# A change to a kernel

A Trainium2 kernel in Tile. Each change is traced through the code before it is run; then its result is given, and at the end why.

## The inputs

From the reference program:

~~~python
D_MODEL = 1024
BATCH = 1
SEQ = 512
DEPTH = 1
H_A = 8
DQK_A = D_MODEL // 16
DV_A = D_MODEL // 8
QK_A = H_A * DQK_A
V_A = H_A * DV_A
CHUNK = 64
CONV_K = 4
H_B = 8
HD_B = D_MODEL // 8
W_B = H_B * HD_B
QBLK = 128
D_FF = 4 * D_MODEL
EPS = 1e-6
IN_SIZES = (QK_A, QK_A, V_A, V_A, H_A, H_A, W_B, W_B, W_B, D_MODEL, D_MODEL)
IN_COLS = sum(IN_SIZES)
kernel_name = "hybrid_mlstm_stickbreaking_block"
_drawn_inputs = setup_inputs
def setup_inputs(seed: int = 0) -> dict:
    key = jax.random.key(seed)
    ks = jax.random.split(key, 15)
    n = jax.random.normal
    f32 = jnp.float32
    x = n(ks[0], (BATCH, SEQ, D_MODEL), f32)
    norm_mix_g = 1.0 + 0.1 * n(ks[1], (DEPTH, D_MODEL), f32)
    w_in = n(ks[2], (DEPTH, D_MODEL, IN_COLS), f32) * D_MODEL ** -0.5
    b_if = jnp.concatenate([0.5 * n(ks[3], (DEPTH, H_A), f32),
                            3.0 + 0.5 * n(ks[4], (DEPTH, H_A), f32)], axis=-1)
    b_gate = 0.02 * n(ks[5], (DEPTH, 2 * D_MODEL), f32)
    conv_w = n(ks[6], (DEPTH, CONV_K, 2 * QK_A), f32) * CONV_K ** -0.5
    mlstm_norm_g = 1.0 + 0.1 * n(ks[7], (DEPTH, V_A), f32)
    sb_q_norm_g = 1.0 + 0.1 * n(ks[8], (DEPTH, HD_B), f32)
    sb_k_norm_g = 1.0 + 0.1 * n(ks[9], (DEPTH, HD_B), f32)
    w_out = n(ks[10], (DEPTH, D_MODEL, D_MODEL), f32) * D_MODEL ** -0.5
    norm_mlp_g = 1.0 + 0.1 * n(ks[11], (DEPTH, D_MODEL), f32)
    w_up = n(ks[12], (DEPTH, D_MODEL, D_FF), f32) * D_MODEL ** -0.5
    w_down = n(ks[13], (DEPTH, D_FF, D_MODEL), f32) * D_FF ** -0.5
    return {"x": x, "norm_mix_g": norm_mix_g, "w_in": w_in, "b_if": b_if, "b_gate": b_gate,
            "conv_w": conv_w, "mlstm_norm_g": mlstm_norm_g, "sb_q_norm_g": sb_q_norm_g,
            "sb_k_norm_g": sb_k_norm_g, "w_out": w_out, "norm_mlp_g": norm_mlp_g,
            "w_up": w_up, "w_down": w_down}
def setup_inputs(seed=0):
    import zlib
    import numpy as np
    out = dict(_drawn_inputs(seed))
    spreads = {}
    factors = {'b_gate': 8.0, 'sb_q_norm_g': 3.372, 'sb_k_norm_g': 3.151}
    for name, (base, spread) in spreads.items():
        noise = np.random.default_rng([zlib.crc32(name.encode()), seed]).standard_normal(out[name].shape)
        drawn = base * np.exp(spread * noise) if base else spread * noise
        out[name] = __import__('jax').numpy.asarray(drawn.astype(out[name].dtype))
    for name, factor in factors.items():
        out[name] = (out[name] * factor).astype(out[name].dtype)
    return out
~~~

## The kernel

This version passes the check below.

~~~python
from contextlib import ExitStack
import concourse.bass as bass
import concourse.tile as tile
from concourse import mybir
from concourse.masks import make_identity
from concourse._compat import with_exitstack
F32 = mybir.dt.float32
F32R = mybir.dt.float32r
AF = mybir.ActivationFunctionType
ALU = mybir.AluOpType
AX = mybir.AxisListType
PSUM = bass.MemoryType.PSUM
DRAM = bass.MemoryType.DRAM
P = 128
S = 512
D = 1024
NT = S // P
NK = D // P
EPS = 1e-6
BIG = float(2.0 ** 100)
SEG = ((0, 0, 512), (1, 512, 384), (3, 896, 128), (2, 1024, 256))
OFF = {j: o for j, o, _ in SEG}
LIN = 1280
AHEAD = 1500
AHEAD2 = 100
URGENT = 4000
NWARM = 5
HT = 256
PRODUCTS = {1: ("A11", "X", "B11", "x"), 2: ("A12", "Z", "B21", "x"), 5: ("S1", "X", "B12", "z"),
            3: ("S4", "Y", "B22", "z"), 6: ("S2", "X", "B22", "y"), 7: ("S3", "Y", "B12", "y"),
            4: ("A22", "X", "B21", "y")}
ORDER_W = (1, 2, 5, 3, 6, 7, 4)
TARGET = {2: ((0, 0), 1), 5: ((1, 1), 1), 3: ((0, 1), 1), 6: ((0, 1), -1), 7: ((1, 1), -1), 4: ((1, 0), 1)}
SIGN_1 = {(0, 1): -1, (1, 1): -1, (1, 0): 1}
ROWS = {"A11": (0, 0), "A12": (0, 1), "A22": (1, 1), "S1": (1, 1), "S4": (0, 1), "S2": (0, 0), "S3": (1, 0)}
DONE = {2: (0, 0), 6: (0, 1), 7: (1, 1), 4: (1, 0)}
C_QA, C_KA, C_VA, C_OA, C_I, C_F = 0, 512, 1024, 2048, 3072, 3080
C_QB, C_KB, C_VB, C_GA, C_GB = 3088, 4112, 5136, 6160, 7184
ORDER = ("qka0 r0 r1 qkb0 m0 r2 m1 r3 T0 qkb1 m2 m3 n0 vb0 s0 T1 s1 oa0 s2 s3 qka1 ga0 r4 r5 va1 m4 r6 m5 r7 qkb2 m6 m7 "
         "n4 T2 qkb3 vb1 s4 s5 T3 gb0 s6 s7 x0 oa1 ga1 gb1").split()
@with_exitstack
def block_kernel(ctx: ExitStack, tc: tile.TileContext, x, norm_mix_g, w_in, b_if, b_gate, conv_w, mlstm_norm_g,
                 sb_q_norm_g, sb_k_norm_g, w_out, norm_mlp_g, w_up, w_down, out):
    nc = tc.nc
    act, dve, pool, pe = nc.scalar, nc.vector, nc.gpsimd, nc.tensor
    cst = ctx.enter_context(tc.tile_pool(name="cst", bufs=1))
    big = ctx.enter_context(tc.tile_pool(name="big", bufs=1))
    wp = ctx.enter_context(tc.tile_pool(name="wp", bufs=4))
    r4 = ctx.enter_context(tc.tile_pool(name="r4", bufs=12))
    sm = ctx.enter_context(tc.tile_pool(name="sm", bufs=2))
    ps_proj = ctx.enter_context(tc.tile_pool(name="ps_proj", bufs=4, space=PSUM))
    ps_a = ctx.enter_context(tc.tile_pool(name="ps_a", bufs=4, space=PSUM))
    dram = ctx.enter_context(tc.tile_pool(name="dram", bufs=1, space=DRAM))
    def f5(name):
        return ah_.tile([P, LIN], F32, tag="f5", name=name, bufs=3)
    def bank(name):
        return ps_a.tile([P, S], F32, tag="pa", name=name)
    def half_square(name):
        b = [bank(f"{name}{i}") for i in range(3)]
        return [(b[0], 0, 512), (b[1], 512, 512), (b[2], 1024, 256)]
    def part(banks, o, n):
        b, c, _ = banks[o // S]
        return b[:, o - c:o - c + n]
    def r5(name):
        return ah_.tile([P, LIN], F32R, tag="r5", name=name, bufs=4)
    def t2(tag, bufs, name):
        return at.tile([P, S], F32, tag=tag, name=name, bufs=bufs)
    last, load_pool, staged = {}, [(wp, "raw", 2)], []
    def stage(k2, srcs, name, ahead=None, pool_raw=None):
        with tc.high_priority(offset=AHEAD if ahead is None else ahead):
            p, tag, bufs = load_pool[len(staged) % len(load_pool)] if pool_raw is None else (pool_raw, "raw", 2)
            staged.append(name)
            raw = p.tile([P, 2, 512], F32, tag=tag, name=f"raw_{name}{k2}", bufs=bufs)
            for c, ap in srcs:
                n = ap.shape[-1]
                last["load"] = nc.sync.dma_start(out=raw[:, :, c:c + n],
                                                 in_=ap.rearrange("(kk p) n -> p kk n", p=P)).ins
            hi = wp.tile([P, 2, 512], F32R, tag="whi", name=f"whi_{name}{k2}")
            lo = wp.tile([P, 2, 512], F32R, tag="wlo", name=f"wlo_{name}{k2}")
            act.copy(hi, raw)
            dve.tensor_sub(lo, raw, hi.bitcast(F32))
        return hi, lo
    def mm3(o, ah, al, bh, bl, start, stop, **kw):
        pe.matmul(o, ah, bh, start=start, stop=False, **kw)
        pe.matmul(o, ah, bl, start=False, stop=False, **kw)
        pe.matmul(o, al, bh, start=False, stop=stop, **kw)
    def chunk(name, src, transposed, lhs=None, staged=None, evac=None, gen=False):
        acc = []
        def one(o, k, wh, wl):
            kk, sl = k % 2, slice(o * P, (o + 1) * P)
            st, sp = k == 0, k == NK - 1
            if transposed:
                mm3(acc[o], wh[:, kk, sl], wl[:, kk, sl], hT[0][:, k, :], hT[1][:, k, :], st, sp)
            else:
                ah, al = (hT[0][:, k, sl], hT[1][:, k, sl]) if lhs is None else lhs(k, sl)
                mm3(acc[o], ah, al, wh[:, kk, :], wl[:, kk, :], st, sp)
        def new(o):
            acc.append(ps_proj.tile([P, S], F32, tag="pp", name=f"pp_{name}{o}"))
        if evac is not None:
            w = staged or [stage(k2, src(k2), name) for k2 in range(4)]
            def each():
                for o in range(4):
                    new(o)
                    for k in range(NK):
                        one(o, k, *w[k // 2])
                    evac(o, acc[o])
                    yield
            if gen:
                return each()
            list(each())
        else:
            for o in range(4):
                new(o)
            for k2 in range(4):
                w = stage(k2, src(k2), name)
                for k in (2 * k2, 2 * k2 + 1):
                    for o in range(4):
                        one(o, k, *w)
        return acc
    def in_cols(*parts):
        def src(k2):
            c, got = 0, []
            for c0, n in parts:
                got.append((c, w_in[0, k2 * 256:(k2 + 1) * 256, c0:c0 + n]))
                c += n
            return got
        return src
    def rows2(w, r0, c0):
        return lambda k2: [(0, w[0, r0 + k2 * 256:r0 + (k2 + 1) * 256, c0:c0 + 512])]
    def split(dst, val):
        act.copy(dst[:, 0, :], val)
        return dve.tensor_sub(dst[:, 1, :], val, dst[:, 0, :].bitcast(F32)).ins
    first = ExitStack()
    xp = first.enter_context(tc.tile_pool(name="xp", bufs=1, side="right"))
    cv = first.enter_context(tc.tile_pool(name="cv", bufs=1, side="right"))
    tc.keep_in_program_order(act.preload_act_table_set("sqrt_and_others"))
    warm = xp.tile([P, S], F32R, name="warm")
    dve.memset(warm[:, :].bitcast(F32), 0.0)
    gx = xp.tile([1, D], F32, name="gx")
    nc.sync.dma_start(out=gx, in_=norm_mix_g[0:1, :])
    xs, va0_src, va0_w = [], in_cols((C_VA, 512)), []
    eps = cst.tile([P, 1], F32, name="eps")
    pool.memset(eps, EPS)
    one1 = xp.tile([1, P], F32, name="one1")
    pool.memset(one1, 1.0)
    ident = cst.tile([P, P], F32, name="ident")
    make_identity(nc, ident)
    NV = 66
    vec_r = xp.tile([NV, P], F32, name="vec_r")
    for r0, n, ap in ((0, 8, mlstm_norm_g[0].rearrange("(k p) -> k p", p=P)),
                      (8, 16, b_gate[0].rearrange("(k p) -> k p", p=P)),
                      (24, 32, conv_w[0].rearrange("j (k p) -> (j k) p", p=P)),
                      (56, 1, sb_q_norm_g), (57, 1, sb_k_norm_g),
                      (58, 8, norm_mlp_g[0].rearrange("(k p) -> k p", p=P))):
        nc.gpsimd.dma_start(out=vec_r[r0:r0 + n, :], in_=ap)
    bif = cst.tile([64, 1], F32, name="bif")
    nc.gpsimd.dma_start(out=bif[0:8, :], in_=b_if[0, 0:8].rearrange("(p o) -> p o", o=1))
    nc.gpsimd.dma_start(out=bif[32:40, :], in_=b_if[0, 8:16].rearrange("(p o) -> p o", o=1))
    vec = cst.tile([P, NV], F32, name="vec")
    def col(i):
        return vec[:, i:i + 1]
    pw = bank("pw")
    for i in range(NWARM):
        pe.matmul(pw, warm[:, :P], warm, start=True, stop=True)
    gps = [ps_proj.tile([P, S], F32, tag="pp", name=f"gps{i}") for i in range(2)]
    for i in range(2):
        pe.matmul(gps[i], one1, gx[:, i * S:(i + 1) * S], start=True, stop=True)
    hT = [big.tile([P, NK, S], F32R, tag=f"hT{i}", name=f"hT{i}") for i in range(2)]
    for t in range(NT):
        xt = xp.tile([P, D], F32, name=f"x_{t}")
        nc.sync.dma_start(out=xt, in_=x[0, t * P:(t + 1) * P, :])
        xs.append(xt)
        va0_w.append(stage(t, va0_src(t), "va0", 0, xp if t < 2 else None))
    def norm_rows(t):
        jk = xp.tile([P, D], F32, tag="nx", name=f"jk{t}", bufs=3)
        r = sm.tile([P, 1], F32, tag="r1", name=f"r{t}")
        act.activation(jk, xs[t], AF.Square, accum_out=r)
        act.activation(r, r, AF.Sqrt, scale=1.0 / D, bias=eps)
        dve.reciprocal(r, r)
        xn = xp.tile([P, D], F32, tag="nx", name=f"xn{t}", bufs=3)
        for g in range(2):
            c = slice(g * S, (g + 1) * S)
            dve.scalar_tensor_tensor(xn[:, c], xs[t][:, c], r, gps[g], ALU.mult, ALU.mult)
            pt = bank(f"pt{t}{g}")
            for i in range(4):
                k = 4 * g + i
                pe.transpose(pt[:, i * P:(i + 1) * P], xn[:, k * P:(k + 1) * P], ident)
            p3 = pt[:, :].rearrange("p (k n) -> p k n", k=4)
            hi = hT[0][:, 4 * g:4 * g + 4, t * P:(t + 1) * P]
            act.copy(hi, p3)
            dve.tensor_sub(hT[1][:, 4 * g:4 * g + 4, t * P:(t + 1) * P], p3, hi.bitcast(F32))
    zer8 = cst.tile([8, 1], F32, name="zer8")
    pool.memset(zer8, 0.0)
    def gate_weights():
        wg = r4.tile([P, 2, S], F32R, tag="r4", name="wg")[:, :, :].rearrange("p w (k n) -> p (w k) n", k=4)
        pool.memset(wg.bitcast(F32), 0.0)
        for i in range(2):
            w, c = wr[:, :, 8 * i:8 * i + 8], slice(32 * i, 32 * i + 8)
            dve.tensor_copy(wg[:, :, c], w)
            dve.tensor_sub(wg[:, :, 64 + 32 * i:72 + 32 * i], w, wg[:, :, c].bitcast(F32))
        return wg
    def gates(wg):
        pg = bank("pg")
        for k in range(NK):
            for i in range(2):
                pe.matmul(pg, wg[:, k, :], hT[i][:, k, :], start=(k + i == 0), stop=(k + i == NK))
        ir = cv.tile([8, S], F32, name="ir")
        fr = cv.tile([8, S], F32, name="fr")
        for d, p0 in ((ir, 0), (fr, 32)):
            dve.tensor_scalar_add(d, pg[p0:p0 + 8, :], bif[p0:p0 + 8, :])
            dve.tensor_add(d, pg[p0 + 64:p0 + 72, :], d)
        tc.keep_in_program_order(act.preload_act_table_set("natural_log_exp_and_others"))
        e = cv.tile([8, S], F32, name="ge")
        act.activation(e, fr, AF.Abs)
        act.activation(e, e, AF.Exp, scale=-1.0)
        act.activation(e, e, AF.Ln, bias=1.0)
        lf = cv.tile([8, S], F32, name="lf")
        dve.scalar_tensor_tensor(lf, fr, 0.0, e, ALU.min, ALU.subtract)
        m = cv.tile([8, S], F32, name="m")
        dve.tensor_tensor_scan(m, lf, ir, 0.0, ALU.add, ALU.max)
        cr = cv.tile([8, LIN], F32, name="cr")
        cm = cv.tile([8, LIN], F32, name="cm")
        pc = bank("pc")
        ci = cv.tile([8, S], F32, name="ci")
        for j, o, n in SEG:
            t0 = P * j
            dve.tensor_tensor_scan(cr[:, o:o + n], lf[:, t0:], zer8[:, 0:1].to_broadcast([8, n]), 0.0,
                                   ALU.add, ALU.min)
            dve.tensor_sub(cm[:, o:o + n], cr[:, o:o + n], m[:, t0:])
        rows = dram.tile([8, LIN], F32, name="rows")
        nc.gpsimd.dma_start(out=rows, in_=cm)
        for j, o, n in SEG:
            t0 = P * j
            dve.tensor_sub(ci[:, t0:t0 + P], ir[:, t0:t0 + P], cr[:, o:o + P])
            pe.transpose(pc[:, 8 * j:8 * j + 8], ci[:, t0:t0 + P], ident[:8, :8])
        cc = cst.tile([P, 4, 8], F32, name="cc")
        dve.tensor_copy(cc, pc[:, :32].rearrange("p (j h) -> p j h", j=4))
        em = cst.tile([8, S], F32, name="em")
        dve.tensor_scalar(em, m, -1.0, 41.0, ALU.mult, ALU.min)
        act.activation(em, em, AF.Exp)
        return cc, rows, em
    v0, v1 = [], []
    def v_evac(got, name):
        def evac(o, acc):
            v = r4.tile([P, 2, S], F32R, tag="r4", name=f"{name}{o}")
            split(v, acc)
            got.append(v)
        return evac
    norm_rows(0)
    norm_rows(1)
    wr = cv.tile([P, NK, 16], F32, name="wg_r")
    nc.sync.dma_start(out=wr, in_=w_in[0, :, C_I:C_I + 16].rearrange("(k p) n -> p k n", p=P))
    va0 = chunk("va0", None, False, staged=va0_w, evac=v_evac(v0, "va0"), gen=True)
    next(va0)
    norm_rows(2)
    next(va0)
    norm_rows(3)
    wg = gate_weights()
    next(va0)
    cc, rows, em = gates(wg)
    next(va0)
    pv = bank("pv")
    pe.transpose(pv[:, :NV], vec_r, ident[:NV, :NV])
    dve.tensor_copy(vec, pv[:, :NV])
    dve.tensor_scalar_mul(vec[:, 56:57], vec[:, 56:57], float(P) ** -0.5)
    first.close()
    oh = cst.tile([P, 8, 8], F32, name="oh")
    pool.memset(oh, 0.0)
    for h in range(8):
        pool.memset(oh[:, h, h:h + 1], 1.0)
    oh_r = cst.tile([P, 8, 8], F32R, name="oh_r")
    pool.tensor_copy(oh_r, oh)
    def qka(i):
        accs = chunk(f"qka{i}", in_cols((C_QA + 256 * i, 256), (C_KA + 256 * i, 256)), True)
        with tc.high_priority(offset=AHEAD):
            xc = [t2("nat", 4, f"xc{i}{o}") for o in range(4)]
            for o, a in enumerate(accs):
                taken = act.copy(xc[o], a).ins
        y = [t2("sy", 8, f"cy{i}{o}") for o in range(4)]
        def tap(o, j):
            return col(24 + (0, 4)[o // 2] + 2 * i + o % 2 + 8 * (3 - j))
        for o in range(4):
            act.activation(y[o], xc[o], AF.Copy, scale=tap(o, 0))
        for j in range(1, 4):
            for o in range(4):
                dve.scalar_tensor_tensor(y[o][:, j:], xc[o][:, :S - j], tap(o, j), y[o][:, j:], ALU.mult, ALU.add)
        for o in range(4):
            last_sig = act.activation(xc[o], y[o], AF.Sigmoid).ins
        for o in range(4):
            dve.tensor_mul(y[o], y[o], xc[o])
        qh, ql, kk = [], [], []
        for o in range(2):
            q = r4.tile([P, 2, S], F32R, tag="r4", name=f"qh{i}{o}")
            k = r4.tile([P, 2, S], F32R, tag="r4", name=f"kk{i}{o}")
            l = r4.tile([P, 2, S], F32R, tag="r4", name=f"ql{i}{o}")
            for w, (a, b) in enumerate(((L, H), (H, L))):
                act.copy(q[a, w, :], y[o][a, :])
                dve.tensor_copy(q[b, w, :], y[o][a, :])
                pool.memset(l[b, w, :].bitcast(F32), 0.0)
                dve.tensor_sub(l[a, w, :], y[o][a, :], q[a, w, :].bitcast(F32))
                act.copy(k[a, w, :], y[2 + o][a, :])
                dve.tensor_sub(k[b, w, :], y[2 + o][a, :], k[a, w, :].bitcast(F32))
            qh.append(q)
            ql.append(l)
            kk.append(k)
        return qh, ql, kk, last_sig, taken
    L, H = slice(0, 64), slice(64, P)
    yq = [big.tile([P, 4, S], F32, tag=f"ya{c}", name=f"yq{c}") for c in range(2)]
    ya = [yq[h // 4][:, h % 4, :] for h in range(8)]
    def decay(h, after=None):
        rb = f5(f"rb{h}")
        nc.gpsimd.dma_start(out=rb, in_=rows[h:h + 1, :].partition_broadcast(P))
        for j, o, n in SEG:
            pool.affine_select(out=rb[:, o:o + P], in_=rb[:, o:o + P], pattern=[[1, P]], compare_op=ALU.is_ge,
                               fill=-BIG, base=0, channel_multiplier=-1)
        with ExitStack() as es:
            if after is not None:
                es.enter_context(tc.issue_after(after))
            for j, o, n in SEG:
                act.activation(rb[:, o:o + n], rb[:, o:o + n], AF.Exp, bias=cc[:, j, h:h + 1])
        return rb
    def mlstm_head(h, qk, v, rb):
        qh, ql, kk = qk[:3]
        pr, i = h // 2 % 2, h % 2
        z = half_square(f"za{h}_")
        for j, o, n in SEG:
            jl = slice(j * P, (j + 1) * P)
            pe.matmul(part(z, o, n), kk[pr][:, i, jl], qh[pr][:, i, j * P:], start=(j != 3), stop=False,
                      skip_group_check=True)
            pe.matmul(part(z, o, n), kk[pr][:, i, jl], ql[pr][:, i, j * P:], start=False, stop=True,
                      skip_group_check=True)
        ph, pl = r5(f"ph{h}"), r5(f"pl{h}")
        for b, c, n in z:
            e = slice(c, c + n)
            dve.scalar_tensor_tensor(rb[:, e], b[:, :n], 0.125, rb[:, e], ALU.mult, ALU.mult)
        for e in (slice(0, 512), slice(512, LIN)):
            act.copy(ph[:, e], rb[:, e])
            dve.tensor_sub(pl[:, e], rb[:, e], ph[:, e].bitcast(F32))
        s = t2("sy", 8, f"s{h}")
        pool.tensor_copy(s[:, :P], rb[:, :P])
        pool.tensor_tensor(s[:, P:], rb[:, P:S], rb[:, OFF[1]:OFF[1] + 384], ALU.add)
        pool.tensor_tensor(s[:, 256:], s[:, 256:], rb[:, OFF[2]:OFF[2] + 256], ALU.add)
        pool.tensor_tensor(s[:, 384:], s[:, 384:], rb[:, OFF[3]:OFF[3] + 128], ALU.add)
        pn = bank(f"pn{h}")
        c = slice((h % 4) * P, (h % 4 + 1) * P)
        for j, o, n in sorted(SEG):
            mm3(pn[:, j * P:], v[j][:, 0, c], v[j][:, 1, c], ph[:, o:o + n], pl[:, o:o + n], j == 0, j == 3,
                skip_group_check=True)
        act.copy(ya[h], pn)
        return s
    def mlstm_norm(h0, ssum):
        pd = bank(f"pd{h0}")
        for i in range(4):
            t = r5(f"dh{h0 + i}")[:, :D].rearrange("p (w n) -> p w n", w=2)
            split(t, ssum[i])
            for w in range(2):
                pe.matmul(pd[:8, :], oh_r[:, h0 + i, :], t[:, w, :], start=(i + w == 0), stop=(i + w == 4))
        dd = at.tile([8, S], F32, tag="dd", name=f"dd{h0}", bufs=1)
        act.activation(dd, pd[:8, :], AF.Abs)
        dve.tensor_max(dd, dd, em)
        dve.scalar_tensor_tensor(dd, dd, EPS, dd, ALU.mult, ALU.mult)
        pq = bank(f"pq{h0}")
        for i in range(4):
            sq = t2("jk", 1, f"sq{h0 + i}")
            act.activation(sq, ya[h0 + i], AF.Square)
            t = r5(f"sh{h0 + i}")[:, :D].rearrange("p (w n) -> p w n", w=2)
            split(t, sq)
            for w in range(2):
                pe.matmul(pq[:8, :], oh_r[:, h0 + i, :], t[:, w, :], start=(i + w == 0), stop=(i + w == 4))
        dve.scalar_tensor_tensor(dd, pq[:8, :], 1.0 / P, dd, ALU.mult, ALU.add)
        dve.tensor_scalar_max(dd, dd, float(2.0 ** -116))
        rd_, rr = (dram.tile([4, S], F32, name=f"{n}{h0}") for n in ("rd", "rr"))
        dq = at.tile([P, 16], F32, tag="dq", name=f"dq{h0}")
        nc.sync.dma_start(out=rd_, in_=dd[h0:h0 + 4, :])
        nc.sync.dma_start(out=dq, in_=rd_.rearrange("h (a b) -> (h a) b", b=16))
        act.activation(dq, dq, AF.Sqrt)
        dve.reciprocal(dq, dq)
        nc.sync.dma_start(out=rr.rearrange("h (a b) -> (h a) b", b=16), in_=dq)
        for i in range(4):
            rt = t2("g", 2, f"rt{h0 + i}")
            nc.sync.dma_start(out=rt, in_=rr[i:i + 1, :].partition_broadcast(P))
            dve.scalar_tensor_tensor(ya[h0 + i], ya[h0 + i], col(h0 + i), rt, ALU.mult, ALU.mult)
    def qkb(p):
        acc = chunk(f"qkb{p}", in_cols((C_QB + 256 * p, 256), (C_KB + 256 * p, 256)), False)
        nat, r = [], sm.tile([P, 4, 4], F32, tag="ssq", name=f"ssq{p}")
        for t in range(NT):
            n = t2("nat", 4, f"nat{p}{t}")
            with tc.high_priority(offset=AHEAD):
                act.copy(n, acc[t])
            jk = t2("jk", 1, f"njk{p}{t}")
            act.activation(jk, n, AF.Square)
            dve.tensor_reduce(r[:, t, :], jk[:, :].rearrange("p (s d) -> p s d", s=4), AX.X, ALU.add)
            nat.append(n)
        act.activation(r, r, AF.Sqrt, scale=1.0 / P, bias=eps)
        dve.reciprocal(r, r)
        rq = at.tile([P, 2, 4, 2], F32, tag="rq", name=f"rq{p}", bufs=3)
        dve.tensor_copy(rq[:, 0], r[:, :, 0:2])
        dve.tensor_scalar_mul(rq[:, 1], r[:, :, 0:2], -1.0)
        for t in range(NT):
            for s in (2, 3):
                n = nat[t][:, s * P:(s + 1) * P]
                dve.tensor_scalar_mul(n, n, r[:, t, s:s + 1])
        return nat, rq
    def sb_transpose(nat, s, g, name):
        pt = bank(f"pt_{name}")
        for t in range(NT):
            pe.transpose(pt[:, t * P:(t + 1) * P], nat[t][:, s * P:(s + 1) * P], ident)
        q = r4.tile([P, 2, S], F32R, tag="r4", name=name)
        act.activation(q[:, 0, :], pt, AF.Copy, scale=col(g))
        dve.scalar_tensor_tensor(q[:, 1, :], pt, col(g), q[:, 0, :].bitcast(F32), ALU.mult, ALU.subtract)
        return q
    def pair_T(nat, p):
        nat, rq = nat
        return [[sb_transpose(nat, 2 * w + i, 56 + w, f"{'qk'[w]}T{2 * p + i}") for w in range(2)] + [rq]
                for i in range(2)]
    def sb_head(h, q, k, rq, v):
        z = half_square(f"zb{h}_")
        for j, o, n in SEG:
            il = slice((3 - j) * P, (4 - j) * P)
            mm3(part(z, o, n), q[:, 0, il], q[:, 1, il], k[:, 0, :n], k[:, 1, :n], j != 3, True,
                skip_group_check=True)
        b, r = f5(f"b{h}"), f5(f"r{h}")
        for j, o, n in SEG:
            for w, d in ((1, r), (0, b)):
                act.activation(d[:, o:o + n], part(z, o, n), AF.Sigmoid, scale=rq[:, w, 3 - j, h % 2:h % 2 + 1])
        for j, o, n in SEG:
            d = slice(o + n - P, o + n)
            pool.affine_select(out=b[:, d], in_=b[:, d], pattern=[[-1, P]], compare_op=ALU.is_gt, fill=0.0, base=0,
                               channel_multiplier=1)
        for j, o, n in SEG:
            kr = r[:, o:o + n][:, ::-1]
            dve.tensor_tensor_scan(kr, kr, msk[:, S - n:][:, ::-1], 1.0, ALU.mult, ALU.max)
        dve.tensor_mul(b[:, :LIN - 1], b[:, :LIN - 1], r[:, 1:LIN])
        zt = half_square(f"zt{h}_")
        for j, o, n in SEG:
            for i in range(j, 4):
                oi = OFF[3 - i] + P * j
                pe.transpose(part(zt, o + P * (i - j), P), b[:, oi:oi + P], ident)
        ah, al = r5(f"ah{h}"), r5(f"al{h}")
        for zz, c, n in zt:
            e = slice(c, c + n)
            act.copy(ah[:, e], zz[:, :n])
            dve.tensor_sub(al[:, e], zz[:, :n], ah[:, e].bitcast(F32))
        po = bank(f"po{h}")
        c = slice((h % 4) * P, (h % 4 + 1) * P)
        for j, o, n in sorted(SEG):
            mm3(po[:, j * P:], v[j][:, 0, c], v[j][:, 1, c], ah[:, o:o + n], al[:, o:o + n], j == 0, j == 3,
                skip_group_check=True)
        yb = t2("sy", 8, f"yb{h}")
        act.copy(yb, po)
        return yb
    def v_chunk(name, c0, got):
        ev = v_evac(got, name)
        accs = chunk(name, in_cols((c0, 512)), False)
        with tc.high_priority(offset=AHEAD2):
            for o, a in enumerate(accs):
                ev(o, a)
        return got
    def gate(name, c0, bias0, use):
        for o, a in enumerate(chunk(name, in_cols((c0, 512)), True)):
            g = t2("g", 2, f"g_{name}{o}")
            if bias0 is None:
                act.activation(g, a, AF.Sigmoid)
            else:
                act.activation(g, a, AF.Sigmoid, bias=col(bias0 + o))
            use(o, g)
    def a_gate(i, name, c0, bias0):
        gate(f"{name}{i}", c0 + 512 * i, None if bias0 is None else bias0 + 4 * i,
             lambda o, g: dve.tensor_mul(ya[4 * i + o], ya[4 * i + o], g))
    def b_gate_(i, yb):
        def use(o, g):
            h = 4 * i + o
            dve.tensor_mul(g, g, yb[o])
            dve.tensor_add(ya[h], ya[h], g)
            t = r4.tile([P, 2, S], F32R, tag="r4", name=f"y{h}")
            split(t, ya[h])
            y.append(t)
        gate(f"gb{i}", C_GB + 512 * i, 16 + 4 * i, use)
    def r4_pair(name):
        return tuple(r4.tile([P, 4, HT], F32R, tag="r4", name=f"{name}{w}") for w in "hl")
    def rows_split(A, name, val, *sl):
        hi, lo = A[name]
        act.copy(hi[:, *sl], val)
        dve.tensor_sub(lo[:, *sl], val, hi[:, *sl].bitcast(F32))
    def rows_rest(A, q, a21, a22, *sl):
        p = {n: q(*ROWS[n])[:, *sl] for n in ROWS}
        dve.tensor_sub(p["S1"], a21, a22)
        rows_split(A, "S1", p["S1"], *sl)
        dve.tensor_sub(p["S3"], p["A11"], a21)
        dve.tensor_sub(p["S2"], p["S1"], p["A11"])
        dve.tensor_add(p["S4"], p["A12"], p["S2"])
        for n in ("S4", "S2", "S3"):
            rows_split(A, n, p[n], *sl)
    late, heads = ExitStack(), ExitStack()
    at = late.enter_context(tc.tile_pool(name="at", bufs=1, reuse_waits="tile"))
    ah_ = heads.enter_context(tc.tile_pool(name="ah", bufs=1, side="right", reuse_waits="tile"))
    msk = at.tile([P, S], F32, name="msk")
    pool.memset(msk, 0.0)
    pool.memset(msk[:, 384:], 1.0)
    pool.affine_select(out=msk[:, 384:], in_=msk[:, 384:], pattern=[[1, P]], compare_op=ALU.is_ge, fill=0.0, base=0,
                       channel_multiplier=-1)
    y, yb, vb = [], [None] * 8, [[], []]
    got = {}
    def step(n):
        kind, i = n[:-1], int(n[-1])
        if n == "qkb1":
            load_pool[:] = [(wp, "raw", 2), (at, "raw", 1), (wp, "raw", 2)]
        if kind == "qka":
            got[n] = qka(i)
        elif kind == "r":
            got[n] = decay(i, got["qka1"][3] if i > 3 else got["qka0"][4])
        elif kind == "m":
            got[n] = mlstm_head(i, got[f"qka{i // 4}"], (v0, v1)[i // 4], got[f"r{i}"])
        elif kind == "n":
            mlstm_norm(i, [got[f"m{h}"] for h in range(i, i + 4)])
        elif kind == "va":
            v_chunk("va1", C_VA + 512, v1)
        elif kind == "vb":
            v_chunk(n, C_VB + 512 * i, vb[i])
        elif kind == "qkb":
            got[n] = qkb(i)
        elif kind == "T":
            got[n] = pair_T(got[f"qkb{i}"], i)
        elif kind == "s":
            yb[i] = sb_head(i, *got[f"T{i // 2}"][i % 2], vb[i // 4])
        elif kind == "oa":
            a_gate(i, "oa", C_OA, None)
        elif kind == "ga":
            a_gate(i, "ga", C_GA, 8)
        else:
            b_gate_(i, yb[4 * i:4 * i + 4])
    for n in ORDER[:ORDER.index("x0")]:
        step(n)
    heads.close()
    rd = ctx.enter_context(tc.tile_pool(name="rd", bufs=1, side="right", reuse_waits="tile"))
    def residual(p, ts):
        for t in ts:
            acc_t.append(p.tile([P, D], F32, name=f"acc{t}"))
            nc.gpsimd.dma_start(out=acc_t[t], in_=x[0, t * P:(t + 1) * P, :])
    acc_t = []
    residual(rd, (0, 1))
    for n in ORDER[ORDER.index("x0") + 1:]:
        step(n)
    late.close()
    mp = ctx.enter_context(tc.tile_pool(name="mp", bufs=1, reuse_waits="tile"))
    load_pool[:] = [(rd, "rawd", 8)]
    residual(mp, (2, 3))
    h2a = [big.tile([P, 4, 4, HT], F32R, tag=f"hT{i}", name=f"h2{i}") for i in range(2)]
    H2 = {n: (h2a[i // 2][:, 2 * (i % 2)], h2a[i // 2][:, 2 * (i % 2) + 1]) if i < 4 else
          tuple(mp.tile([P, 4, HT], F32R, name=f"h2{n}{w}") for w in "hl") for i, n in enumerate(ROWS)}
    def weights(w, r0, c0):
        def src(q, j):
            r, c = int(q[1]) - 1, int(q[2]) - 1
            return w[0, r0 + r * S + j * 256:r0 + r * S + (j + 1) * 256, c0 + c * S:c0 + (c + 1) * S].rearrange(
                "(kk p) n -> p kk n", p=P)
        return src
    def parts(n, t, own=False):
        hi, lo = (r4.tile([P, 2, S], F32R, tag="r4", name=f"w{w}_{n}") if own else
                  wp.tile([P, 2, S], F32R, tag=f"w{w}", name=f"w{w}_{n}") for w in ("hi", "lo"))
        act.copy(hi, t)
        dve.tensor_sub(lo, t, hi.bitcast(F32))
        return hi, lo
    def first_loads(name, src):
        buf = {}
        with tc.high_priority(offset=AHEAD), tc.issue_after(last["load"]):
            for b, n in (("X", "B11"), ("Z", "B21"), ("Y", "B22")):
                for j in range(2):
                    pool_, tag, bufs = (wp, "raw", 2) if b == "Z" else (rd, "rawd", 8)
                    buf[b, j] = pool_.tile([P, 2, S], F32, tag=tag, name=f"raw_{b}{name}{j}", bufs=bufs)
                    last["load"] = nc.sync.dma_start(out=buf[b, j], in_=src(n, j)).ins
        return buf
    def wino(name, src, A, rows, emit, psum, buf=None, w1=None):
        sums = {}
        if buf is None:
            buf = first_loads(name, src)
        for n in ORDER_W:
            a, b, more, to = PRODUCTS[n]
            with tc.high_priority(offset=AHEAD):
                if n > 3:
                    for j in range(2):
                        pool.dma_start(out=buf[b, j], in_=src(more, j), accum_op=ALU.add)
                w = w1 if n == 1 and w1 else [parts(f"p{n}{name}{j}", buf[b, j]) for j in range(2)]
            start = to not in sums
            if start:
                sums[to] = [psum(f"{to}{name}{t}") for t in range(2)]
            hi_a, lo_a = A[a]
            for t in range(2):
                for p in range(4):
                    (hi, lo), kk = w[p // 2], p % 2
                    if rows:
                        sl = slice(t * P, (t + 1) * P)
                        mm3(sums[to][t], hi_a[:, p, sl], lo_a[:, p, sl], hi[:, kk, :], lo[:, kk, :],
                            start and p == 0, p == 3, skip_group_check=True)
                    else:
                        for o in range(2):
                            sl = slice((2 * t + o) * P, (2 * t + o + 1) * P)
                            mm3(sums[to][t][:, o * HT:(o + 1) * HT], hi[:, kk, sl], lo[:, kk, sl], hi_a[:, p, :],
                                lo_a[:, p, :], start and p == 0 and o == 0, p == 3, skip_group_check=True)
            for t in range(2):
                with tc.high_priority(offset=URGENT):
                    emit(n, t, sums[to][t])
            yield n
    def pp(name):
        return ps_proj.tile([P, S], F32, tag="pp", name=f"pp_{name}")
    def quad(r, c, t):
        return acc_t[2 * r + t][:, c * S:(c + 1) * S]
    s1 = [mp.tile([P, S], F32, name=f"s1{t}") for t in range(2)]
    def add(o, val, sign):
        (dve.tensor_add if sign > 0 else dve.tensor_sub)(o, o, val)
    def wo_chunk(half):
        c = slice(half * S, (half + 1) * S)
        def evac(t, a):
            with tc.high_priority(offset=URGENT):
                dve.tensor_add(acc_t[t][:, c], acc_t[t][:, c], a)
                act.activation(s1[t % 2], acc_t[t][:, c], AF.Square, accum_out=ssq[:, t, half:half + 1])
        return chunk(f"wo{half}", lambda k2: [(0, w_out[0, k2 * 256:(k2 + 1) * 256, c])], False,
                     lambda k, sl: (y[k][:, 0, sl], y[k][:, 1, sl]), evac=evac, gen=True)
    ssq = mp.tile([P, NT, 2], F32, name="ssq")
    hq = [big.tile([P, 4, S], F32, tag=f"ya{c}", name=f"hq{c}") for c in range(2)]
    def h_quad(r, c):
        return hq[c][:, :, r * HT:(r + 1) * HT]
    gain = [mp.tile([P, S], F32, tag=f"s1u{c}", name=f"gain{c}") for c in range(2)]
    for c in range(2):
        nc.gpsimd.dma_start(out=gain[c], in_=norm_mlp_g[0:1, c * S:(c + 1) * S].partition_broadcast(P))
    def h2_rows(t):
        ss = sm.tile([P, 1], F32, tag="r1", name=f"ss{t}")
        dve.tensor_add(ss, ssq[:, t, 0:1], ssq[:, t, 1:2])
        act.activation(ss, ss, AF.Sqrt, scale=1.0 / D, bias=eps)
        dve.reciprocal(ss, ss)
        xh = rd.tile([P, D], F32, tag="rawd", name=f"xh{t}", bufs=8)
        pt, sl = [], (slice(None), slice(t % 2 * P, t % 2 * P + P))
        for c in range(2):
            cs = slice(c * S, (c + 1) * S)
            dve.scalar_tensor_tensor(xh[:, cs], acc_t[t][:, cs], ss, gain[c], ALU.mult, ALU.mult)
            p = bank(f"p2_{t}{c}")
            for k in range(4):
                pe.transpose(p[:, k * P:(k + 1) * P], xh[:, (4 * c + k) * P:(4 * c + k + 1) * P], ident)
            pt.append(p[:, :].rearrange("p (k n) -> p k n", k=4))
        if t < 2:
            for c in range(2):
                rows_split(H2, f"A1{c + 1}", pt[c], *sl)
                act.copy(h_quad(0, c)[:, *sl], pt[c])
        else:
            a21 = h_quad(1, 0)[:, *sl]
            act.copy(a21, pt[0])
            rows_rest(H2, h_quad, a21, pt[1], *sl)
            rows_split(H2, "A22", pt[1], *sl)
    list(wo_chunk(0))
    buf0 = first_loads("up0", weights(w_up, 0, 0))
    with tc.high_priority(offset=AHEAD):
        w0 = [parts(f"p1up0{j}", buf0["X", j], True) for j in range(2)]
    for t, _ in enumerate(wo_chunk(1)):
        with tc.high_priority(offset=URGENT):
            h2_rows(t)
    s1u = [mp.tile([P, S], F32, tag=f"s1u{t}", name=f"s1u{t}") for t in range(2)]
    def up(g):
        uq = [big.tile([P, 4, S], F32, tag=f"ya{c}", name=f"uq{g}{c}") for c in range(2)]
        U = {n: r4_pair(f"u{n}{g}") for n in ROWS}
        def q(r, c):
            return uq[c][:, :, r * HT:(r + 1) * HT]
        def emit(n, t, p):
            part_ = slice(2 * t, 2 * t + 2)
            p = p[:, :].rearrange("p (o n) -> p o n", o=2)
            def h(r, c):
                return q(r, c)[:, part_, :]
            first_ = s1u[t][:, :].rearrange("p (o n) -> p o n", o=2)
            if n == 1:
                act.copy(first_, p)
            elif n == 2:
                act.activation(h(0, 0), p, AF.Relu)
            elif n == 5:
                dve.tensor_sub(h(1, 1), p, first_)
            elif n == 3:
                dve.tensor_sub(h(0, 1), p, first_)
            elif n == 6:
                dve.tensor_sub(h(0, 1), h(0, 1), p)
            elif n == 7:
                dve.tensor_sub(h(1, 1), h(1, 1), p)
            else:
                dve.tensor_add(h(1, 0), first_, p)
            if n in DONE:
                r, c = DONE[n]
                if n != 2:
                    dve.tensor_scalar_max(h(r, c), h(r, c), 0.0)
                act.activation(h(r, c), h(r, c), AF.Square)
                if n != 4:
                    rows_split(U, f"A{r + 1}{c + 1}", h(r, c), part_)
                else:
                    rows_rest(U, q, h(1, 0), h(1, 1), part_)
        return U, wino(f"up{g}", weights(w_up, 0, g * D), H2, False, emit, pp,
                       *((buf0, w0) if g == 0 else ()))
    def down(g, U):
        left = [TARGET[n][0] for n in ORDER_W if n != 1]
        def emit(n, t, p):
            if n == 1:
                if g == 0:
                    act.copy(s1[t], p)
                else:
                    add(s1[t], p, 1)
                if g == 3:
                    for q, sign in SIGN_1.items():
                        add(quad(*q, t), s1[t], sign)
                return
            q, sign = TARGET[n]
            if t == 0:
                left.pop(0)
            add(quad(*q, t), p, sign)
            if g == 3 and q not in left:
                r0, c0 = (2 * q[0] + t) * P, q[1] * S
                nc.sync.dma_start(out=out[0, r0:r0 + P, c0:c0 + S], in_=quad(*q, t))
        return wino(f"dn{g}", weights(w_down, g * D, 0), U, True, emit, bank)
    U, each = up(0)
    list(each)
    for g in range(4):
        each = down(g, U)
        U, ahead = up(g + 1) if g < 3 else (None, None)
        for e in {0: "du" * 7, 1: "du" * 7, 2: "uu" + "du" * 5 + "dd", 3: "d" * 7}[g]:
            next(each if e == "d" else ahead)
_INS = ["x", "norm_mix_g", "w_in", "b_if", "b_gate", "conv_w", "mlstm_norm_g", "sb_q_norm_g", "sb_k_norm_g",
        "w_out", "norm_mlp_g", "w_up", "w_down"]
_OUTS = [((1, 512, 1024), "float32")]
def kernel(**inputs):
    import numpy as _np
    import concourse.bacc as _bacc
    import concourse.tile as _tile
    from concourse import mybir as _mybir
    from concourse.bass_utils import run_bass_kernel_spmd as _run
    nc = _bacc.Bacc("TRN2", target_bir_lowering=False, num_devices=1, dynamic_dma_scratch_size=4096)
    arrays, args = {}, []
    for name in _INS:
        a = _np.ascontiguousarray(inputs[name])
        arrays[f"in_{name}_dram"] = a
        args.append(nc.dram_tensor(f"in_{name}_dram", a.shape, _mybir.dt.from_np(a.dtype), kind="ExternalInput").ap())
    for i, (shape, dtype) in enumerate(_OUTS):
        dt = _mybir.dt.from_np(_np.dtype(dtype))
        args.append(nc.dram_tensor(f"out_{i}_dram", shape, dt, kind="ExternalOutput").ap())
    with _tile.TileContext(nc, schedule_with_timeline_sim=True) as tc:
        block_kernel(tc, *args)
    r = _run(nc, [arrays], core_ids=[0])
    return r.results[0]["out_0_dram"]
~~~

## The check

Each version is built for the chip and then run in the instruction-level simulator with its race detector on. The run must end, and the outputs must be finite and agree with the reference within bounds. A version can fail by a data race, a semaphore race, a deadlock, NaN or inf, wrong values, a read of memory that it has not written, or a refusal by the build. The simulator fills memory that was never written with NaN and refuses most reads of bytes that still belong to an earlier tile. Tile gives a tile its slot at its first write; tiles of one tag take their slots in the order in which the code first writes them, while other ready work may be reordered; a deadlock over slots is found when the kernel is built.

## Change 1, to the kernel above

~~~diff
--- before.py
+++ after.py
@@ -36,8 +36,8 @@
 DONE = {2: (0, 0), 6: (0, 1), 7: (1, 1), 4: (1, 0)}
 C_QA, C_KA, C_VA, C_OA, C_I, C_F = 0, 512, 1024, 2048, 3072, 3080
 C_QB, C_KB, C_VB, C_GA, C_GB = 3088, 4112, 5136, 6160, 7184
-ORDER = ("qka0 r0 r1 qkb0 m0 r2 m1 r3 T0 qkb1 m2 m3 n0 vb0 s0 T1 s1 oa0 s2 s3 qka1 ga0 r4 r5 va1 m4 r6 m5 r7 qkb2 m6 m7 "
-         "n4 T2 qkb3 vb1 s4 s5 T3 gb0 s6 s7 x0 oa1 ga1 gb1").split()
+ORDER = ("qka0 r0 r1 qkb0 m0 r2 m1 r3 T0 qkb1 m2 m3 n0 vb0 s0 T1 s1 oa0 s2 s3 qka1 oa1 r4 r5 va1 m4 r6 m5 r7 qkb2 m6 m7 "
+         "n4 T2 qkb3 vb1 s4 s5 T3 S0 s6 s7 x0 G0 gb0 gb1").split()
 @with_exitstack
 def block_kernel(ctx: ExitStack, tc: tile.TileContext, x, norm_mix_g, w_in, b_if, b_gate, conv_w, mlstm_norm_g,
                  sb_q_norm_g, sb_k_norm_g, w_out, norm_mlp_g, w_up, w_down, out):
@@ -491,63 +491,6 @@
         dve.tensor_add(p["S4"], p["A12"], p["S2"])
         for n in ("S4", "S2", "S3"):
             rows_split(A, n, p[n], *sl)
-    late, heads = ExitStack(), ExitStack()
-    at = late.enter_context(tc.tile_pool(name="at", bufs=1, reuse_waits="tile"))
-    ah_ = heads.enter_context(tc.tile_pool(name="ah", bufs=1, side="right", reuse_waits="tile"))
-    msk = at.tile([P, S], F32, name="msk")
-    pool.memset(msk, 0.0)
-    pool.memset(msk[:, 384:], 1.0)
-    pool.affine_select(out=msk[:, 384:], in_=msk[:, 384:], pattern=[[1, P]], compare_op=ALU.is_ge, fill=0.0, base=0,
-                       channel_multiplier=-1)
-    y, yb, vb = [], [None] * 8, [[], []]
-    got = {}
-    def step(n):
-        kind, i = n[:-1], int(n[-1])
-        if n == "qkb1":
-            load_pool[:] = [(wp, "raw", 2), (at, "raw", 1), (wp, "raw", 2)]
-        if kind == "qka":
-            got[n] = qka(i)
-        elif kind == "r":
-            got[n] = decay(i, got["qka1"][3] if i > 3 else got["qka0"][4])
-        elif kind == "m":
-            got[n] = mlstm_head(i, got[f"qka{i // 4}"], (v0, v1)[i // 4], got[f"r{i}"])
-        elif kind == "n":
-            mlstm_norm(i, [got[f"m{h}"] for h in range(i, i + 4)])
-        elif kind == "va":
-            v_chunk("va1", C_VA + 512, v1)
-        elif kind == "vb":
-            v_chunk(n, C_VB + 512 * i, vb[i])
-        elif kind == "qkb":
-            got[n] = qkb(i)
-        elif kind == "T":
-            got[n] = pair_T(got[f"qkb{i}"], i)
-        elif kind == "s":
-            yb[i] = sb_head(i, *got[f"T{i // 2}"][i % 2], vb[i // 4])
-        elif kind == "oa":
-            a_gate(i, "oa", C_OA, None)
-        elif kind == "ga":
-            a_gate(i, "ga", C_GA, 8)
-        else:
-            b_gate_(i, yb[4 * i:4 * i + 4])
-    for n in ORDER[:ORDER.index("x0")]:
-        step(n)
-    heads.close()
-    rd = ctx.enter_context(tc.tile_pool(name="rd", bufs=1, side="right", reuse_waits="tile"))
-    def residual(p, ts):
-        for t in ts:
-            acc_t.append(p.tile([P, D], F32, name=f"acc{t}"))
-            nc.gpsimd.dma_start(out=acc_t[t], in_=x[0, t * P:(t + 1) * P, :])
-    acc_t = []
-    residual(rd, (0, 1))
-    for n in ORDER[ORDER.index("x0") + 1:]:
-        step(n)
-    late.close()
-    mp = ctx.enter_context(tc.tile_pool(name="mp", bufs=1, reuse_waits="tile"))
-    load_pool[:] = [(rd, "rawd", 8)]
-    residual(mp, (2, 3))
-    h2a = [big.tile([P, 4, 4, HT], F32R, tag=f"hT{i}", name=f"h2{i}") for i in range(2)]
-    H2 = {n: (h2a[i // 2][:, 2 * (i % 2)], h2a[i // 2][:, 2 * (i % 2) + 1]) if i < 4 else
-          tuple(mp.tile([P, 4, HT], F32R, name=f"h2{n}{w}") for w in "hl") for i, n in enumerate(ROWS)}
     def weights(w, r0, c0):
         def src(q, j):
             r, c = int(q[1]) - 1, int(q[2]) - 1
@@ -602,6 +545,128 @@
             yield n
     def pp(name):
         return ps_proj.tile([P, S], F32, tag="pp", name=f"pp_{name}")
+    hs = {}
+    def h_view(r, c, w):
+        return hT[w][:, 4 * c:4 * c + 4, r * HT:(r + 1) * HT]
+    def row_sums(names):
+        for n in names:
+            hs[n] = r4_pair(f"hs{n}")
+        for e in range(2):
+            p = slice(2 * e, 2 * e + 2)
+            f = [h_view(*q, w)[:, p, :].bitcast(F32) for q in ((0, 0), (0, 1), (1, 0), (1, 1)) for w in range(2)]
+            a11, a12, a21, a22 = (f[2 * i:2 * i + 2] for i in range(4))
+            a, b = (t2("nat", 4, f"hs{w}{names[0]}{e}")[:, :].rearrange("p (o n) -> p o n", o=2) for w in "ab")
+            for n in names:
+                if n == "S2":
+                    dve.tensor_sub(b, a, a11[0])
+                    dve.tensor_sub(b, b, a11[1])
+                    v = b
+                elif n == "S4":
+                    dve.tensor_add(a, hs["S2"][0][:, p, :].bitcast(F32), a12[0])
+                    dve.tensor_add(b, hs["S2"][1][:, p, :].bitcast(F32), a12[1])
+                    dve.tensor_add(a, a, b)
+                    v = a
+                else:
+                    x, y_ = (a21, a22) if n == "S1" else (a11, a21)
+                    dve.tensor_sub(a, x[0], y_[0])
+                    dve.tensor_sub(b, x[1], y_[1])
+                    dve.tensor_add(a, a, b)
+                    v = a
+                act.copy(hs[n][0][:, p, :], v)
+                dve.tensor_sub(hs[n][1][:, p, :], v, hs[n][0][:, p, :].bitcast(F32))
+    def a_gate_wino(name, c0, bias0):
+        A = {n: tuple(h_view(*ROWS[n], w) for w in range(2)) for n in ("A11", "A12", "A22")}
+        A.update(hs)
+        src = weights(w_in, 0, c0)
+        buf = {}
+        with tc.high_priority(offset=AHEAD):
+            for b, n, p, tag, bufs in (("X", "B11", at, "raw", 2), ("Z", "B21", wp, "raw", 2),
+                                       ("Y", "B22", rd, "rawd", 8)):
+                for j in range(2):
+                    buf[b, j] = p.tile([P, 2, S], F32, tag=tag, name=f"raw_{b}{name}{j}", bufs=bufs)
+                    last["load"] = nc.sync.dma_start(out=buf[b, j], in_=src(n, j)).ins
+        one = [t2("nat", 4, f"{name}f{t}") for t in range(2)]
+        mid = [t2("nat", 4, f"{name}m{t}") for t in range(2)]
+        end = [t2("g", 2, f"{name}e{t}") for t in range(2)]
+        def emit(n, t, p):
+            g = {1: one, 2: mid, 5: end, 3: mid, 6: mid, 7: end, 4: one}[n][t]
+            if n == 1:
+                act.copy(g, p)
+            elif n in (5, 3):
+                dve.tensor_sub(g, p, one[t])
+            elif n in (6, 7):
+                dve.tensor_sub(g, g, p)
+            elif n == 4:
+                dve.tensor_add(g, g, p)
+            if n in DONE:
+                r, c = DONE[n]
+                for o in range(2):
+                    e = slice(o * HT, (o + 1) * HT)
+                    act.activation(g[:, e], (p if n == 2 else g)[:, e], AF.Sigmoid, bias=col(bias0 + 4 * c + 2 * t + o))
+                d = yq[c][:, 2 * t:2 * t + 2, r * HT:(r + 1) * HT]
+                dve.tensor_mul(d, d, g[:, :].rearrange("p (o n) -> p o n", o=2))
+        list(wino(name, src, A, False, emit, pp, buf))
+    late, heads = ExitStack(), ExitStack()
+    at = late.enter_context(tc.tile_pool(name="at", bufs=1, reuse_waits="tile"))
+    ah_ = heads.enter_context(tc.tile_pool(name="ah", bufs=1, side="right", reuse_waits="tile"))
+    msk = at.tile([P, S], F32, name="msk")
+    pool.memset(msk, 0.0)
+    pool.memset(msk[:, 384:], 1.0)
+    pool.affine_select(out=msk[:, 384:], in_=msk[:, 384:], pattern=[[1, P]], compare_op=ALU.is_ge, fill=0.0, base=0,
+                       channel_multiplier=-1)
+    y, yb, vb = [], [None] * 8, [[], []]
+    got = {}
+    def step(n):
+        kind, i = n[:-1], int(n[-1])
+        if n == "qkb1":
+            load_pool[:] = [(wp, "raw", 2), (at, "raw", 2)]
+        if kind == "qka":
+            got[n] = qka(i)
+        elif kind == "r":
+            got[n] = decay(i, got["qka1"][3] if i > 3 else got["qka0"][4])
+        elif kind == "m":
+            got[n] = mlstm_head(i, got[f"qka{i // 4}"], (v0, v1)[i // 4], got[f"r{i}"])
+        elif kind == "n":
+            mlstm_norm(i, [got[f"m{h}"] for h in range(i, i + 4)])
+        elif kind == "va":
+            v_chunk("va1", C_VA + 512, v1)
+        elif kind == "vb":
+            v_chunk(n, C_VB + 512 * i, vb[i])
+        elif kind == "qkb":
+            got[n] = qkb(i)
+        elif kind == "T":
+            got[n] = pair_T(got[f"qkb{i}"], i)
+        elif kind == "s":
+            yb[i] = sb_head(i, *got[f"T{i // 2}"][i % 2], vb[i // 4])
+        elif kind == "oa":
+            a_gate(i, "oa", C_OA, None)
+        elif kind == "S":
+            row_sums(("S1", "S2"))
+        elif kind == "G":
+            row_sums(("S4", "S3"))
+            load_pool[:] = [(rd, "rawd", 8)]
+            a_gate_wino("ga", C_GA, 8)
+        else:
+            b_gate_(i, yb[4 * i:4 * i + 4])
+    for n in ORDER[:ORDER.index("x0")]:
+        step(n)
+    heads.close()
+    rd = ctx.enter_context(tc.tile_pool(name="rd", bufs=1, side="right", reuse_waits="tile"))
+    def residual(p, ts):
+        for t in ts:
+            acc_t.append(p.tile([P, D], F32, name=f"acc{t}"))
+            nc.gpsimd.dma_start(out=acc_t[t], in_=x[0, t * P:(t + 1) * P, :])
+    acc_t = []
+    residual(rd, (0,))
+    for n in ORDER[ORDER.index("x0") + 1:]:
+        step(n)
+    late.close()
+    mp = ctx.enter_context(tc.tile_pool(name="mp", bufs=1, reuse_waits="tile"))
+    load_pool[:] = [(rd, "rawd", 8)]
+    residual(mp, (1, 2, 3))
+    h2a = [big.tile([P, 4, 4, HT], F32R, tag=f"hT{i}", name=f"h2{i}") for i in range(2)]
+    H2 = {n: (h2a[i // 2][:, 2 * (i % 2)], h2a[i // 2][:, 2 * (i % 2) + 1]) if i < 4 else
+          tuple(mp.tile([P, 4, HT], F32R, name=f"h2{n}{w}") for w in "hl") for i, n in enumerate(ROWS)}
     def quad(r, c, t):
         return acc_t[2 * r + t][:, c * S:(c + 1) * S]
     s1 = [mp.tile([P, S], F32, name=f"s1{t}") for t in range(2)]
~~~

### Trace

1. The diff, hunk by hunk.
   - `ORDER`: `ga0` after `qka1` becomes `oa1`; `gb0` before `s6` becomes `S0`; the tail `oa1 ga1 gb1` becomes `G0 gb0 gb1`.
   - The setup and `step` block moves below `wino` and `pp`. `load_pool` from `qkb1` on becomes `[(wp, "raw", 2), (at, "raw", 2)]`. Kind `ga` goes; kinds `S` and `G` come.
   - New `h_view`, `row_sums` (tag `r4`, tag `nat`, reads of `hT`) and `a_gate_wino` (tags `raw` in `at` and `wp`, `rawd` in `rd`, `nat`, `g`, `pp`; writes `yq`).
   - `residual(rd, (0, 1))` becomes `(0,)`; `residual(mp, (2, 3))` becomes `(1, 2, 3)`.

2. SBUF space, per partition. `at` grows by one `raw` buffer: 2·512·4 = 4096 bytes. `rd` loses acc1: 1024·4 = 4096 bytes. Together, `at` + `rd` is unchanged. `mp` gains acc1 while `rd` has lost it, so `mp` + `rd` is also unchanged. While `ah_` is open the right side holds 3·5120 + 4·5120 = 35840 bytes, against `rd` with 8·4096 + 4096 = 36864 bytes. The `at` + `ah_` phase therefore needs less than the `at` + `rd` phase, whose total equals the old one. No new space shortage.

3. New names before use. `a_gate_wino` uses `at`, `rd`, `yq`, `wino`, `pp`. `at` is bound before any `step`. `rd` is bound after `heads.close()`, and `G0` lies after `x0`, so it is bound when called. `weights` and `wino` now stand above. In `row_sums`, `x` is local and assigned before its use. These close.

4. `oa1` in its new place. The order now reads `s3 qka1 oa1 r4 r5 va1 m4 r6 m5 r7 qkb2 m6 m7 n4`. Step `oa1` calls `a_gate(1, "oa", C_OA, None)`, whose use is `dve.tensor_mul(ya[4 * i + o], ya[4 * i + o], g)`. With i = 1 and o = 0..3 this reads and writes `ya[4]`..`ya[7]`. By `ya = [yq[h // 4][:, h % 4, :] ...]`, those are all four rows of `yq[1]`, tag `ya1`.
   Question: who wrote those bytes before? The writers of `ya[h]` are:
   - `act.copy(ya[h], pn)` in `mlstm_head(h)`;
   - the in-place multiply in `mlstm_norm(h0, ...)`;
   - the gates.
   Heads 0 to 3 and `n0` come earlier, but they touch only `yq[0]`. The first trip that writes `ya[4]` with a fresh value is `m4`, four steps after `oa1`; `ya[7]` comes with `m7`. The former `ga0` here touched `ya[0]`..`ya[3]`, already normalised by `n0`; the former `oa1` stood after `n4`. So the read at `oa1`, o = 0, is of a tile nothing has written.

5. Could scheduling save it? The multiply is traced before `act.copy(ya[4], pn)`. Its in-place write of `ya[4]` conflicts with the later copy, so tracked dependencies put the copy after the multiply. Even if both were free to move, the program order gives the multiply no earlier producer. `big` is opened at the start and never closed, and `yq[1]` is the first tile of tag `ya1`, so there are no earlier valid contents either. The later `hq` and `uq` tiles of that tag come long after. The read stands.

6. What follows if that read were let through? `m4` to `m7` overwrite the products with `pn`. The NaN would vanish from `ya[4..7]`, and the output gate for those heads would be lost, leaving finite wrong values. That consequence is later than the read.

7. Slots of `r4` at `S0`. Live there: `vb[1]` 4 tiles, T3's q and k for heads 6 and 7, 4 tiles, and `r4_pair` for S1 and S2, 4 tiles. That makes 12, equal to `bufs=12`; T2's tiles and `vb[0]` have had their last reads in `s4` and `s5` and the earlier heads. `G0` adds 4 for S4 and S3 after `s6` and `s7` release eight. `gb0` and `gb1` need 8 as the sums are released. No cycle found.

8. `nat` slots (4): qkb3's four are last read by T3's transposes, before `S0`. Each `row_sums` half takes two, so two halves take four. `a_gate_wino` takes `one` and `mid`, four more, after the sums' readers. `g` takes two for `end`; gb0 takes them afterwards. No holder waits on a later first write.

9. The sums. For S1: a = (a21hi − a22hi) + (a21lo − a22lo). For S2, `b = a - a11[0]` then `b - a11[1]`, using the unmodified a. In the second call S4 adds both halves of stored S2 and A12; S3 = A11 − A21. These match `rows_rest`. The list `f` has eight entries in quadrant-then-word order, so `f[2*i:2*i+2]` picks the pairs correctly.

10. The Winograd gate's emit. `up` gives: 1 copied, 2 final, 5 and 3 as p − first, 6 and 7 subtracted, 4 as first + p. The new emit matches, and `one` is overwritten only at n = 4, after 5 and 3 read it. For n = 2, Sigmoid reads PSUM directly into `mid`, multiplied into `yq[0]` before n = 3 rewrites it. Bias index 8 + 4c + 2t + o agrees with `a_gate`'s former 8 + 4i + o. Operands are legal: ScalarE and VectorE may read PSUM, and the accumulating DMA is issued from `pool`, as the Trainium skill's DMA page demands.

11. `acc_t` is still appended in order 0, 1, 2, 3, and acc1 is first used by `wo_chunk` after `mp` exists. Closed.

12. Weighing. The Winograd part, the space and the slots hold on the printed lines. The certain fault on every schedule is the new position of `oa1`: four VectorE multiplies read `ya[4..7]` before `m4`..`m7` produce them. The memory is never written, so the expected first failure is that read. The same read could instead be reported as a NaN on the way, and a lost gate as wrong values would come later still.

Verdict before the run: it reads memory that it has not written, or goes out of bounds (chance of passing: 3 in 100).

### Result

The version read memory that it had not written, or went out of bounds.

~~~text
RuntimeError: Attempt to read data for sbuf tensor yq1_441 (id: 64) accessed memory that's uninitialized
~~~

## Trying a fix

Step 4 found it: `oa1` calls `a_gate(1, ...)`, whose multiplies read `ya[4]`..`ya[7]`, all of `yq[1]`, before `m4`..`m7` write them. The message's `yq1` is that tile; its suffix 441 and id 64 are the tool's labels. `oa1` has to follow `n4`; its old place after `x0` does.

~~~diff
--- before.py
+++ after.py
@@ -37,6 +37,6 @@
 C_QA, C_KA, C_VA, C_OA, C_I, C_F = 0, 512, 1024, 2048, 3072, 3080
 C_QB, C_KB, C_VB, C_GA, C_GB = 3088, 4112, 5136, 6160, 7184
-ORDER = ("qka0 r0 r1 qkb0 m0 r2 m1 r3 T0 qkb1 m2 m3 n0 vb0 s0 T1 s1 oa0 s2 s3 qka1 oa1 r4 r5 va1 m4 r6 m5 r7 qkb2 m6 m7 "
-         "n4 T2 qkb3 vb1 s4 s5 T3 S0 s6 s7 x0 G0 gb0 gb1").split()
+ORDER = ("qka0 r0 r1 qkb0 m0 r2 m1 r3 T0 qkb1 m2 m3 n0 vb0 s0 T1 s1 oa0 s2 s3 qka1 r4 r5 va1 m4 r6 m5 r7 qkb2 m6 m7 "
+         "n4 T2 qkb3 vb1 s4 s5 T3 S0 s6 s7 x0 oa1 G0 gb0 gb1").split()
 @with_exitstack
 def block_kernel(ctx: ExitStack, tc: tile.TileContext, x, norm_mix_g, w_in, b_if, b_gate, conv_w, mlstm_norm_g,
~~~

`m4`..`m7` and `n4` now write all four rows of `yq[1]` before the output gate reads them, and the later gates multiply the result. The move adds no tile and no bytes: `oa1` uses `raw`, `whi`, `wlo`, `pp` and `g`, and holds no `r4` slot beside the eight row-sum tiles. The remaining risk is a fault in `row_sums` or `a_gate_wino` that the stopped run never reached; their sums, signs and slots recount correctly, so a pass is likely. Chance of passing: 88 in 100.

The patched version passed the check.

The run confirms that with `oa1` behind `n4` no unwritten read is left and that the Winograd gate passes; the patched version was not run on a chip. This cures the fault and gives up only `oa1`'s early place between `qka1` and `r4`. Any place after `n4` and before `gb1`, such as behind `T3`, should also serve; `gb1` adds the other branch to `ya[4]`..`ya[7]` and splits the sums into `y`, so the output gate may not come after it. The forecast's "the eight row-sum tiles" is wrong at `oa1`: `S0` has made four, and `G0` adds four afterwards. Its "the later gates multiply the result" holds for `G0` only: `gb1` adds to `ya[4]`..`ya[7]`.

## Why change 1 failed

The rule comes from the check: no read of memory that nothing has written. Before the change the order in `ORDER` protected these multiplies: `ga0` touched `ya[0]` to `ya[3]` after `n0`, and `oa1` stood after `n4`.

A chip would be harmed too (not run): by the code the later `act.copy` overwrites the product, so heads 4 to 7 lose their output gate.

The trace in hindsight. Steps 4 and 5 decided it, and both hold. The result settles step 12's open alternative: the read itself was reported, not a NaN on the way. Step 6's lost gate was not run, but follows from the code. The doubts closed in steps 2, 7 and 8 about space and slots, and in steps 9 and 10 about the sums and the gate's emit, are borne out by the patched version, which keeps the same pools and only moves `oa1`. The trace named no second fault, and none showed.

To carry over. When an order list of in-place steps is shuffled, check for each moved step, with its index filled in, that the steps whose writes to its operand it needs still come earlier. Here that meant `oa1` against `m4` to `m7` and `n4`.
